# A change to a kernel

A Trainium2 kernel in raw Bass. Each change is traced through the code before it is run; then its result is given, and at the end why.

## The inputs

From the reference program:

~~~python
D_MODEL = 1024
BATCH = 1
SEQ = 512
DEPTH = 2
HEAD_DIM = 64
ATTN_W = D_MODEL // 2
N_Q_HEADS = ATTN_W // HEAD_DIM
N_KV_HEADS = N_Q_HEADS // 4
GQA_GROUP = N_Q_HEADS // N_KV_HEADS
KV_W = N_KV_HEADS * HEAD_DIM
CONV_W = D_MODEL // 4
CONV_HEADS = CONV_W // HEAD_DIM
CONV_K = 3
FFT_W = D_MODEL // 4
FFT_GROUP_DIM = 64
FFT_GROUPS = FFT_W // FFT_GROUP_DIM
MIX_W = ATTN_W + CONV_W + FFT_W
IN_SIZES = (ATTN_W, KV_W, KV_W, ATTN_W, CONV_W, CONV_W, CONV_W, CONV_W, FFT_W, FFT_W)
IN_W = sum(IN_SIZES)
GRID_W = 64
ROPE_THETA = 10000.0
ROPE_HALF = HEAD_DIM // 2
Q_BLOCK = 128
RMS_EPS = 1e-6
LN_EPS = 1e-5
DEEPNORM_ALPHA = (2 * DEPTH) ** 0.25
DEEPNORM_BETA = (8 * DEPTH) ** -0.25
ADA_SCALE = 0.1
N_EVEN = (DEPTH + 1) // 2
N_ODD = DEPTH // 2
D_FF = 2816
FFN_RES = 0.5
NORM_EPS = 1e-6
CHUNK = 64
CONV_W_2 = 4
GLA_HEADS = 4
GLA_DK = 64
GLA_DV = 128
GLA_LORA = 16
GLA_GATE_NORM = 16.0
GLA_QK = GLA_HEADS * GLA_DK
GLA_V = GLA_HEADS * GLA_DV
GDN_HEADS = 4
GDN_DK = 128
def setup_inputs(seed=0):
    out = dict(first_inputs(seed))
    for name, value in second_inputs(seed + 1).items():
        if name != "x":
            out[name + "_2"] = value
    return out
def setup_inputs(seed=0):
    import zlib
    import numpy as np
    out = dict(_drawn_inputs(seed))
    spreads = {}
    factors = {'b_ada': 4.133,
     'q_gain': 8.0,
     'k_gain': 8.0,
     'rwkv_a0_2': 3.509,
     'rwkv_k_k_2': 12.143,
     'rwkv_ln_w_2': 2.96,
     'rwkv_ln_b_2': 6.693,
     'lru_ba_2': 64.0,
     'lru_bx_2': 45.066,
     'lru_conv_b_2': 3.206}
    for name, (base, spread) in spreads.items():
        noise = np.random.default_rng([zlib.crc32(name.encode()), seed]).standard_normal(out[name].shape)
        drawn = base * np.exp(spread * noise) if base else spread * noise
        out[name] = __import__('jax').numpy.asarray(drawn.astype(out[name].dtype))
    for name, factor in factors.items():
        out[name] = (out[name] * factor).astype(out[name].dtype)
    return out
~~~

## The kernel

This version passes the check below. Parts that the changes do not touch are left out, as marked.

~~~python
from contextlib import ExitStack
import numpy as np
import concourse.bass as bass
from concourse import mybir
F32 = mybir.dt.float32
F32R = mybir.dt.float32r
ALU = mybir.AluOpType
ACT = mybir.ActivationFunctionType
AX_X = mybir.AxisListType.X
P = 128
D = 1024
T = 512
# ... lines 13 to 16 left out
CH = 64
# ... lines 18 to 26 left out
LEVELS = 6
# ... lines 28 to 77 left out
CSTS = [("ident", P), ("onesD", P), ("cos", T), ("sin", T), ("reset", T), ("incl", P), ("strict", P),
        *[(f"{m}c", CH) for m in ("ident", "incl", "strict", *[f"lev{b}" for b in range(LEVELS)])], ("hidec", CH), ("ones128", P), ("ones1", P),
# ... lines 80 to 93 left out
    def signal(step=None):
# ... lines 95 to 104 left out
def write_program(nc, known, x_in, w_k, w_d0, w_d1, w_shift, w_ada, c_in, vec_in, cst_in, small_in, dft_in, out):
    with ExitStack() as ctx:
# ... lines 107 to 122 left out
        GATE = sb("silu_gate", [P, 4, T])
# ... lines 124 to 128 left out
        STATE = sb("state", [P, 4 * P])
        NORM = sb("norm_columns", [P, 12])
        PS = [ctx.enter_context(nc.psum_tensor(f"bank{i}", [P, T], F32)) for i in range(8)]
# ... lines 132 to 148 left out
        pe_signal, pe_so_far, pe_done = step_counter("pe", sem("pe_steps"), known, seen)
        act_signal, act_so_far, act_done = step_counter("act", sem("act_steps"), known, seen)
        dve_signal, dve_so_far, dve_done = step_counter("dve", sem("dve_steps"), known, seen)
        def v(name, j=0):
            return VEC[:, VCOL[name] + j:VCOL[name] + j + 1]
        def cst(name, a=0, b=None):
            c, n = CCOL[name]
            return CST[:, c + a:c + (n if b is None else b)]
# ... lines 157 to 168 left out
        def col(tt, w=P):
# ... lines 170 to 205 left out
        for q, half in enumerate(HALVES):
            FFN_GROUPS += [("pair", q, p, w) for p in range(half) for w in range(2)]
# ... lines 208 to 231 left out
        LOWER, SCORE, STATE_KEPT = [tile(28), tile(29)], [tile(30), tile(31)], tile(27)
        DXS, DXT = [tile(25), tile(26)], [cst("cos"), cst("sin")]
        DNT, DNXS = [tile(9), tile(10)], [cst("sel"), STATE[:]]
# ... lines 235 to 247 left out
        KEYED = [tile(i) for i in (32, 33, 34, 35)]
        Z = [tile(40), tile(41), cst("sin"), cst("sel")]
        XS, XT = [tile(12), tile(22)], [tile(23), cst("cos")]
        NT, NXS = [GATE[:, 0, :], GATE[:, 1, :]], [GATE[:, 2, :], GATE[:, 3, :]]
# ... lines 252 to 254 left out
        def by_head(ap):
            return ap.rearrange("p (h c) -> p h c", c=CH)
        def mask_heads(name):
            return cst(name + "c").unsqueeze(1).broadcast_to([P, 8, CH])
# ... lines 259 to 330 left out
        def _(pe):
            def mm(o, lhsT, rhs, start=True, stop=True):
                return pe.matmul(o, lhsT, rhs, start=start, stop=stop, skip_group_check=True)
            def step(ins, *name):
                ins.then_inc(*pe_signal(name if len(name) > 1 else name[0]))
# ... lines 336 to 405 left out
            def spread(norm):
                pe.wait_ge(*dve_done("rstd", norm))
                for tt in range(TT):
                    ins = mm(PS[7][:, col(tt)], RSTD[:, 0, 4 + tt:5 + tt].broadcast_to([P, P]), cst("ident"))
# ... lines 410 to 415 left out
            def layer_norm(norm):
# ... lines 417 to 426 left out
                elif norm[0] == "ln":
# ... lines 428 to 439 left out
                    for tt in range(TT):
                        ins = mm(PS[6][:, col(tt)], NORM[:, 8 + tt:9 + tt].broadcast_to([P, P]), cst("ident"))
# ... lines 442 to 456 left out
            def token_major(name, t0, n, bank):
                for t in range(n):
                    pe.wait_ge(tile_copied, COPIED[name] + t0 + t + 1)
                    for tt in range(TT):
                        ins = pe.transpose(PS[bank + t][:, col(tt)], tile(t0 + t)[:, col(tt)], cst("ident"))
                    step(ins, "turn", name, t)
            def first_block(l):
# ... lines 464 to 503 left out
                def scores(p):
# ... lines 505 to 515 left out
                    step(ins, "score", l, p)
                def turn(p, s):
# ... lines 518 to 522 left out
                    for st in range(TT):
                        ins = pe.transpose(PS[4 + s][:, col(st)], probs(p, s)[:, col(st)], cst("ident"))
# ... lines 525 to 615 left out
            def ffn(f):
# ... lines 617 to 626 left out
                for q, half in enumerate(HALVES):
# ... lines 628 to 632 left out
                    for j in range(first, 2 * half):
# ... lines 634 to 640 left out
                    u0, n = UNIT0[f"down{f}{q}"], half // 2
                    for t in range(KT):
                        bank_free("down", q, t)
                        for part in range(2):
# ... lines 645 to 647 left out
                            for k in range(n):
# ... lines 649 to 651 left out
                                ins = product(o, wh[:, col(k)], wl[:, col(k)], HID[:, x, :], HID[:, 12 + x, :],
                                              x == 0, x == half - 1)
                            ins.then_inc(unit_used, 1)
                post_rms(f)
            def even_mixer():
# ... lines 657 to 675 left out
                def decay_inputs():
                    pe.wait_ge(*act_done("gate", 1))
                    pick = cst("ident", DA_ROW, DA_ROW + 64).rearrange("p (w x) -> p w x", w=2)[:, :, 0:4]
# ... lines 679 to 690 left out
                def turn_values(h):
# ... lines 692 to 694 left out
                    for tt in range(TT):
                        ins = pe.transpose(PS[5 + h % 2][:, col(tt)], tile(GV + h)[:, col(tt)], cst("ident"))
                    step(ins, "vtok", h)
                def turn_gla_keys():
                    for j in range(2):
                        pe.wait_ge(*dve_done("kdec", j))
                        for tt in range(TT):
                            ins = pe.transpose(PS[3 + j][:, col(tt)], tile(27 + j)[:, col(tt)], cst("ident"))
# ... lines 703 to 744 left out
                def turn_keys(h):
# ... lines 746 to 754 left out
                    for tt in range(TT):
                        ins = pe.transpose(bank[:, col(tt)], tile(DK + h)[:, col(tt)], cst("ident"))
# ... lines 757 to 765 left out
                def decay_rows(g):
# ... lines 767 to 769 left out
                    step(mm(PS[3 + g].rearrange("p (h c) -> p h c", c=CH), cst("ident"),
# ... lines 771 to 777 left out
                def spread_head(c, h):
                    for tt in range(TT):
                        ins = mm(PS[7][:, col(tt)], small(c)[:, 4 * tt + h:4 * tt + h + 1].broadcast_to([P, P]), cst("ident"))
# ... lines 781 to 801 left out
                                         tile(DK + h)[:, col(c, CH)], BIG[:, DK + h:DK + h + 5:4, col(c, CH)])
                        step(ins, "dkq", tt)
                def each_block():
                    for x in range(2):
# ... lines 806 to 830 stand in the diff
                        pe.wait_ge(*dve_done("dqk", h - 1))
                    else:
                        pe.wait_ge(*dve_done("glascaled", 2))
                    spread_head(C_EGC, h)
                def turn_delta_values(h):
                    pe.wait_ge(*(act_done("dvtok", h - 1) if h else dve_done("dqk", 3)))
                    pe.wait_ge(*act_done("dsilu", 8 + h))
                    for tt in range(TT):
                        ins = pe.transpose(PS[7][:, col(tt)], tile(DV + h)[:, col(tt)], cst("ident"))
# ... lines 840 to 849 left out
                        mm(PS[6][:, h * P + r:h * P + r + CH], STATE[:, col(h)], tile(DQ + h)[:, col(c, CH)],
                           start=(h == 0 and r == 0), stop=False)
                def solved(c):
                    tt, r = c // 2, slice(CH * (c % 2), CH * (c % 2) + CH)
# ... lines 854 to 861 stand in the diff
                    step(ins, "dx", c)
                def to_state(c):
                    tt, r = c // 2, slice(CH * (c % 2), CH * (c % 2) + CH)
                    pe.wait_ge(*act_done("dv", c))
# ... lines 866 to 873 left out
                def delta_squares(tt):
# ... lines 875 to 877 left out
                    for h in range(4):
                        at = 4 * tt + h
                        ins = mm(PS[3 if tt == 3 else 7][:, at:at + 1], DXS[tt % 2][:, col(h)], cst("ones128", 0, 1))
                    step(ins, "dms", tt)
                def delta_scale(tt):
# ... lines 883 to 885 left out
                    for h in range(4):
                        at = 4 * tt + h
                        ins = mm(ROW_BANK[tt][:, col(h)], small(C_RSTD)[:, at:at + 1].broadcast_to([P, P]), cst("ident"))
                    step(ins, "drows", tt)
                leading_units(u0, [dense_bank(name, j)[:] for j in range(LEAD)], name)
                for j in range(LEAD, U_SOLVE):
# ... lines 892 to 938 left out
                    elif j == 21:
                        gla_scale(2)
                    if j not in (15, 19):
                        part(j, 6 if j == 10 else 5 if j == 18 else 4, KT)
# ... lines 943 to 950 stand in the diff
                    nx(0, level)
                    nx(1, level)
                    if level % 2:
                        part(u, 4, 6)
# ... lines 955 to 1069 left out
            def rwkv():
# ... lines 1071 to 1082 left out
                def tokens(tt):
                    for q in TOKEN_ORDER[tt > 0]:
# ... lines 1085 to 1089 left out
                        for j in range(4):
                            ins = pe.transpose(PS[4 + q][:, col(j)], tile(base + j)[:, col(tt)], cst("ident"))
                        step(ins, "rtok", tt, q)
                def each_matrix():
                    for j in range(4):
                        for s in range(2):
                            for r in (0, CH):
                                yield j, s, r, hc(2 * j + s)
                def key_values(tt):
                    pe.wait_ge(*act_done("rtok", tt, 0))
                    pe.wait_ge(*dve_done("raak", tt))
# ... lines 1101 to 1132 stand in the diff
                    step(ins, "rw", tt)
                    if tt < 2:
                        pe.wait_ge(*act_done("rtok", 3, g))
                    else:
                        pe.wait_ge(*dve_done("ruc", 3))
                    for j, s, r, h in each_matrix():
                        ins = mm(PS[4 + g][r:r + CH, h], XT[g][r:r + CH, h], Z[tt][r:r + CH, h])
                    step(ins, "ru", tt)
# ... lines 1141 to 1146 left out
                    return ins
                def from_state(c):
                    if c == 0:
                        return
# ... lines 1151 to 1157 stand in the diff
                            f = slice(CH * s, CH * s + CH)
                            ins = mm(PS[4 + s][r:r + CH, col(j, CH)], tile(24 + j)[f, col(c, CH)], STATE[f, col(j, CH)])
                    step(ins, "rws", c)
                    pe.wait_ge(*pe_done("ryc", c - 1))
# ... lines 1162 to 1168 left out
                def to_state(c):
                    tt, r = c // 2, CH * (c % 2)
                    pe.wait_ge(*(dve_done("ruc", c) if c else act_done("ru", 0)))
# ... lines 1172 to 1228 left out
                for tt in range(1, TT):
                    matrices(tt)
                    key_values(tt - 1)
                    tokens(tt)
# ... lines 1233 to 1240 stand in the diff
                        nx(a, level)
                        nx(b, level)
                        if together:
                            from_state(c)
# ... lines 1245 to 1302 left out
        def _(act):
            def a(o, i, func, *name, bias=0.0, scale=1.0, chain=True, accum=None):
                extra = {} if accum is None else {"accum_out": accum}
                ins = nc.scalar.activation(o, i, func, bias=bias, scale=scale, **extra)
                ins.then_inc(*act_signal((name if len(name) > 1 else name[0]) if name else None))
                if chain:
                    act.wait_ge(*act_so_far())
# ... lines 1310 to 1313 left out
            def kept_rstd(norm):
                act.wait_ge(*pe_done("spread", norm))
                a(RSTD[:, 1, :], PS[7][:], ACT.Copy, "rstd", norm, chain=False)
# ... lines 1317 to 1325 left out
            def shifted_squares(k, l):
                act.wait_ge(*dve_done("xs", ("pln", l), k))
# ... lines 1328 to 1337 left out
            def following_norm(l):
# ... lines 1339 to 1344 left out
                a(NORM[:, 8:12], PS[0][:, 0:T:P], ACT.Copy, "mean", norm, chain=False)
                a(NORM[:, 0:4], PS[0][:, 0:T:P], ACT.Square, "off", norm, chain=False)
                variance_root(norm)
            def high(u):
# ... lines 1349 to 1354 left out
                nc.scalar.activation(WH[:, u % SPLIT, 0:w], RING[:, u % SLOTS, 0:w], ACT.Copy).then_inc(unit_high, 1)
            def split_tiles(name, source, after=None):
                for k in range(KT):
                    act.wait_ge(*(after or dve_done("t", name, k)))
                    a(H[:, k, :], source(k), ACT.Copy, "t", name, k, chain=False)
            def project(name, dest=None, scale=None):
                u0, c0 = UNIT0[name], COPIED[name]
                for j in range(COUNT[name]):
                    if dest is not None:
# ... lines 1364 to 1368 left out
                        nc.scalar.activation(tile(dest + j), dense_bank(name, j)[:], ACT.Copy,
                                             scale=1.0 if scale is None else scale(j)).then_inc(tile_copied, 1)
                    high(u0 + j + SPLIT)
                    if name.startswith("firstout"):
                        l = int(name[8])
                        if j == 4:
                            act.wait_ge(*pe_done("mean4", ("pln", l)))
                            a(tile(18), PS[6][:], ACT.Copy, "mean4", ("pln", l), scale=2.0, chain=False)
# ... lines 1377 to 1393 left out
            def pre_norm(name, w, after):
                for k in range(KT):
                    act.wait_ge(*after(k))
                    a(H[:, k, :], X[:, k, :], ACT.Copy, "t", name, k, scale=v("nw", w * 8 + k), chain=False)
                    a(tile(k), X[:, k, :], ACT.Square, "sq", name, k, chain=False)
            def turned(name, t0, n, bank):
                for t in range(n):
                    act.wait_ge(*pe_done("turn", name, t))
                    a(tile(t0 + t), PS[bank + t][:], ACT.Copy, "turn", name, t, chain=False)
            def first_block(l):
# ... lines 1404 to 1413 left out
                for j in range(K0, FILLING):
                    evict(j, ACT.Copy)
# ... lines 1416 to 1421 left out
                def turned_probs(p, s):
# ... lines 1423 to 1425 left out
                    a(BIG[:, 24 + 4 * s:28 + 4 * s, col(p % 4)], by_tt(PS[4 + s][:]), ACT.Copy, "pT", l, p, s, chain=False)
                def ft(tt):
                    act.wait_ge(*pe_done("ft", l, tt))
                    a(tile(TURNED_BY_FT[tt]), PS[6 + tt][:], ACT.Copy, "ft", l, tt, chain=False)
                def high_of_output(k):
                    act.wait_ge(*(dve_done("yattn", l, k) if k < 4 else dve_done("conv", l, k - 4) if k < 6 else
                                  dve_done("four", l, k - 6)))
                    a(H[:, k, :], tile(Y_FIRST[k]), ACT.Copy, "t", f"firstout{l}", k, chain=False)
                for p in range(PAIRS + 1):
                    if p % 2 == 0 and 2 <= p <= 12:
                        if p == 2:
                            act.wait_ge(*dve_done("rope", l, 4))
                        evict(FILLING + p // 2 - 1, ACT.Copy)
                    if p == 12:
                        act.wait_ge(*dve_done("conv", l, 1))
                        act.wait_ge(*pe_done("fmix", l))
                        a(GATE[:, 2, :], PS[6][:], ACT.Copy, "fmix", l, chain=False)
# ... lines 1443 to 1462 left out
            def ffn(f):
                for q, half in enumerate(HALVES):
# ... lines 1465 to 1469 left out
                    for p in range(half):
# ... lines 1471 to 1478 left out
                        a(HID[:, p, :], GATE[:, 2 + p % 2, :], ACT.Copy, "hidden", f, q, p, chain=False)
                    if q == 1:
                        root_table()
                    for t in range(KT):
# ... lines 1483 to 1485 left out
                        if q == 0:
                            act.wait_ge(unit_used, down + 2 * t + 2)
                            a(tile(24 + t), ffn_bank("down", 0, t)[:], ACT.Copy, "downed", f, 0, t, chain=False)
# ... lines 1489 to 1493 left out
            def even_mixer():
# ... lines 1495 to 1522 left out
                def turned_values(h):
                    act.wait_ge(*pe_done("vtok", h))
                    a(tile(GV + h), PS[5 + h % 2][:], ACT.Copy, "vtok", h, chain=False)
                def turned_gla_keys():
                    for j in range(2):
                        act.wait_ge(*pe_done("kdT", j))
                        a(tile(25 + j), PS[3 + j][:], ACT.Copy, "kdT", j, chain=False)
                def first_tap(j):
# ... lines 1531 to 1534 left out
                    a(tile(y), tile(EVEN_TILE[j]), ACT.Copy, "tap", t, scale=v("gdnconv", 36 + t), chain=False)
# ... lines 1536 to 1541 left out
                def turned_keys(h):
# ... lines 1543 to 1546 left out
                    for tt in range(TT):
                        a(GATE[:, h, col(tt)], bank[:, col(tt)], ACT.Copy, *(("kdec", h) if tt == TT - 1 else ()),
                          scale=small(C_KDEC)[:, 4 * tt + h:4 * tt + h + 1], chain=False)
                def gla_output(h):
                    act.wait_ge(*pe_done("o", "gla", h))
# ... lines 1552 to 1559 stand in the diff
                        a(tile(DV + h)[:, col(tt)], PS[7][:, col(tt)], ACT.Copy, *(("dvtok", h) if tt == TT - 1 else ()),
                          scale=small(C_KLEN)[:, 4 * tt + h:4 * tt + h + 1], chain=False)
                def silu_of(j):
                    act.wait_ge(tile_copied, c0 + j + 1)
                    a(tile(EVEN_TILE[j]), tile(EVEN_TILE[j]), ACT.Silu, "silu", j, chain=False)
                def solved(c):
                    tt, r = c // 2, slice(CH * (c % 2), CH * (c % 2) + CH)
                    act.wait_ge(*pe_done("dx", c))
                    a(BIG[r, DV:DV + 4, col(tt)], by_tt(PS[4][r, :]), ACT.Copy, "dv", c, chain=False)
                def output(tt):
# ... lines 1570 to 1572 left out
                    a(DXS[tt % 2], PS[6][:], ACT.Square, chain=False)
                    a(BIG[:, DQ:DQ + 4, col(tt)], by_tt(PS[6][:]), ACT.Copy, "dsq", tt, chain=False)
# ... lines 1575 to 1612 left out
                    if j == 18:
                        for g in range(2):
                            act.wait_ge(*dve_done("fade0", g))
                            a(FADE[g], FADE[g], ACT.Exp, "fade", g, chain=False)
# ... lines 1617 to 1628 stand in the diff
                        high(u0 + j + SPLIT)
                        if level == 5:
                            turned_delta_values(3)
                        silu_of(j)
# ... lines 1633 to 1646 left out
                def split(k):
                    act.wait_ge(*(dve_done("y", k) if k < 4 else dve_done("dscaled", 3)))
                    a(H[:, k, :], tile(Y_MIX[0][k]), ACT.Copy, "t", "mixout0", k, chain=False)
# ... lines 1650 to 1660 left out
            def odd_projection():
# ... lines 1662 to 1688 left out
                for j in range(N_ODD):
# ... lines 1690 to 1704 left out
                    else:
# ... lines 1706 to 1709 left out
                        a(tile(SHIFTED[j]), raw(j), ACT.Copy, "kept", j, scale=KEPT[:, SHIFTED[j]:SHIFTED[j] + 1],
# ... lines 1711 to 1754 left out
            def rwkv():
                for tt in range(TT):
                    if tt:
# ... lines 1758 to 1760 left out
                        a(Z[tt - 1], PS[4][:], ACT.Copy, "rz", tt - 1, chain=False)
                    else:
                        act.wait_ge(*dve_done("bonus", 3))
                    for q in TOKEN_ORDER[tt > 0]:
                        base = TOKENS[q][1]
                        act.wait_ge(*pe_done("rtok", tt, q))
                        a(BIG[:, base:base + 4, col(tt)], by_tt(PS[4 + q][:]), ACT.Copy, "rtok", tt, q, chain=False)
# ... lines 1768 to 1770 left out
                act.wait_ge(*pe_done("rz", 3))
                a(Z[3], PS[4][:], ACT.Copy, "rz", 3, chain=False)
                def output(tt):
                    act.wait_ge(*pe_done("ryc", 2 * tt + 1))
# ... lines 1775 to 1785 stand in the diff
                            a(BIG[:, 24:28, tt * P + CH * odd:tt * P + CH * odd + CH],
                              by_head(PS[2 * (tt % 2) + 1 - odd][:, 0:256]), ACT.Copy,
                              *(("rw", tt) if odd else ()), chain=False)
                        act.wait_ge(*pe_done("ru", tt))
                        a(Z[tt], PS[4 + tt % 2][:], ACT.Copy, "ru", tt, chain=False)
                def high_of_lru(k):
                    a(H[:, k, :], tile(Y_MIX[1][k]), ACT.Copy, "t", "mixout1", k, chain=False)
# ... lines 1793 to 1798 left out
                def high_of_output(tt):
                    act.wait_ge(*dve_done("rfinal", tt))
                    if tt < 3:
                        a(H[:, 4:8, col(tt)], BIG[:, 0:4, col(tt)], ACT.Copy, "ty", tt, chain=False)
                    else:
                        for j in range(4):
                            a(H[:, 4 + j, col(tt)], tile(j)[:, col(tt)], ACT.Copy, "t", "mixout1", 4 + j, chain=False)
# ... lines 1806 to 1826 left out
            for l in range(DEPTH):
                if l:
                    following_norm(l)
                else:
# ... lines 1831 to 1836 left out
                    for side in range(2):
                        act.wait_ge(*pe_done("modrow", side))
                        a(GATE[0:1, 2 + side, :], PS[side][0:1, :], ACT.Copy, "modrow", side, chain=False)
# ... lines 1840 to 1867 left out
        def _(dve):
            ve = nc.vector
            def d(ins, *name, chain=True, pair=False):
                ins.then_inc(*dve_signal((name if len(name) > 1 else name[0]) if name else None))
                steps, value = dve_so_far()
                if pair:
                    dve.wait_ge(steps, value - 1)
                elif chain:
                    dve.wait_ge(steps, value)
# ... lines 1877 to 1931 left out
            def residual_norm(l):
                norm = ("pln", l)
                d(ve.tensor_tensor(tile(15), X[:, 7, :], tile(18), ALU.subtract), "xs", norm, KT - 1)
# ... lines 1935 to 2048 left out
            def first_block(l):
# ... lines 2050 to 2108 left out
                for p in range(PAIRS + 1):
# ... lines 2110 to 2112 left out
                    if p < PAIRS:
                        dve.wait_ge(*pe_done("score", l, p))
# ... lines 2115 to 2146 left out
            def residual(l):
                norm = ("pln", l)
                def shifted(k):
                    d(ve.tensor_tensor(tile(8 + k), X[:, k, :], tile(18), ALU.subtract), "xs", norm, k, chain=False)
# ... lines 2151 to 2191 left out
            def ffn(f):
# ... lines 2193 to 2196 left out
                for q, half in enumerate(HALVES):
                    up, down = UNIT0[f"ffn{f}{q}"], UNIT0[f"down{f}{q}"]
                    for p in range(half):
# ... lines 2200 to 2226 left out
            def even_mixer():
# ... lines 2228 to 2262 left out
                def decay_rows():
                    for g in range(2):
                        d(ve.tensor_tensor(by_head(GC_ROWS[g]), two_tts(g, small(C_GC)), mask_heads("ident"), ALU.mult),
# ... lines 2266 to 2296 left out
                def fade_difference(g):
                    dve.wait_ge(*pe_done("gcrows", g))
                    d(ve.tensor_tensor(by_head(FADE[g]), by_head(PS[3 + g][:]), two_tts(g, small(C_GC)), ALU.subtract),
                      "fade0", g, chain=False)
                def fade_masked():
                    for g in range(2):
                        dve.wait_ge(*act_done("fade", g))
                        d(ve.tensor_tensor(by_head(FADE[g]), by_head(FADE[g]), two_tts(g, small(C_D)), ALU.mult), chain=(g == 1))
# ... lines 2305 to 2307 left out
                def key_products(tt):
                    dve.wait_ge(*pe_done("dkq", tt))
                    kq = PS[3 + tt].rearrange("p (h x c) -> p h x c", h=4, x=2)
                    at = slice(256 * (tt % 2), 256 * (tt % 2) + 256)
                    fade = by_head(FADE[tt // 2][:, at])
# ... lines 2313 to 2342 stand in the diff
                        d(ve.tensor_tensor(tile(x + h), tile(x + h), PS[7][:], ALU.mult), *(("dqk", h) if x == DQ else ()),
                          chain=False)
                def from_values(c):
                    tt, r = c // 2, slice(CH * (c % 2), CH * (c % 2) + CH)
# ... lines 2347 to 2382 left out
                for j in range(U_SOLVE):
# ... lines 2384 to 2417 left out
                        fade_masked()
                        query_lengths()
                        gla_scaled(0)
                    elif 20 <= j <= 21:
# ... lines 2422 to 2435 stand in the diff
                        scaled(U_SOLVE + level // 2)
                for c in range(NCH):
                    if c:
                        from_values(c)
# ... lines 2440 to 2613 left out
            def rwkv():
                dve.wait_ge(unit_used, UNIT0["mix1"] + N_ODD)
                for tt in range(TT):
# ... lines 2617 to 2629 left out
                    for s in range(2):
                        masked(by_head(GATE[:, tt, 256 * s:256 * s + 256]), 2 + s, 1, "strict", *(("raak", tt) if s else ()))
                    for s in range(2):
                        masked(by_head(KEYED[tt][:, 256 * s:256 * s + 256]), s, 1, "strict")
                    dve.wait_ge(*pe_done("rtok", tt, 2))
                    for s in range(2):
# ... lines 2636 to 2673 stand in the diff
                    tt, r = c // 2, slice(CH * (c % 2), CH * (c % 2) + CH)
                    dve.wait_ge(*act_done("ru", tt))
                    dve.wait_ge(*pe_done("rws", c))
                    for s in range(2):
                        z = Z[tt][r, 256 * s:256 * s + 256]
                        d(ve.tensor_tensor(z, z, PS[4 + s][r, 0:256], ALU.add), *(("ruc", c) if s else ()), chain=False)
                def new_state(c):
# ... lines 2681 to 2691 left out
                    if c < NCH - 2:
                        decay = STAT[:, 2, :].rearrange("p (j c) -> p j c", c=NCH)[:, :, c + 1:c + 2]
                        d(ve.tensor_tensor(by_head(STATE[:, 256:512]), by_head(STATE[:, 0:256]),
                                           decay.broadcast_to([P, 4, CH]), ALU.mult))
                low(UNIT0["mixout1"] + 3)
                for half in range(2):
# ... lines 2698 to 2716 stand in the diff
                      "h", "mixout1", k, chain=False)
                def group_norm(tt, stage):
                    y = BIG[:, 0:4, col(tt)]
                    if stage == 0:
# ... lines 2721 to 2803 left out
def _weights(a):
# ... lines 2805 to 2813 left out
    def ffn(i, j):
        at = 0
        for half, down in zip(HALVES, (down0, down1)):
            f = slice(at * P, (at + half) * P)
            g, u = _units(a["ffn_w_gate_2"][i, j][:, f]), _units(a["ffn_w_up_2"][i, j][:, f])
            k_units.append(np.stack([g, u], 1).reshape(2 * half, P, UNIT))
            w = a["ffn_w_down_2"][i, j][f].reshape(2, half // 2, P, KT, P)
            down.append(w.transpose(3, 0, 2, 1, 4).reshape(2 * KT, P, half // 2 * P))
            at += half
# ... lines 2823 to 2887 left out
def _constants():
# ... lines 2889 to 2893 left out
    half = 32
    inv_freq = (f32(1.0) / (f32(10000.0) ** (np.arange(0, half, 2, dtype=f32) / f32(half)))).astype(f32)
    row, column = np.arange(T) // 64, np.arange(T) % 64
    p = np.arange(P)
    position = np.where((p % 64 < half)[:, None], row, column).astype(f32)
# ... lines 2899 to 2909 left out
    put("ident", np.eye(P))
    put("incl", same & (query >= key))
    put("strict", same & (query > key))
    blocks = {name: out[0:CH, CCOL[name][0]:CCOL[name][0] + CH] for name in ("ident", "incl", "strict")}
# ... lines 2914 to 2920 stand in the diff
    put("onesD", 1.0 / D)
    put("ones128", 1.0 / P)
    put("ones1", 1.0)
    put("blk1", (key // 64 == query // 64))
# ... lines 2925 to 2973 left out
~~~

## The check

Each version is built for the chip and then run in the instruction-level simulator with its race detector on. The run must end, and the outputs must be finite and agree with the reference within bounds. A version can fail by a data race, a semaphore race, a deadlock, NaN or inf, wrong values, a read of memory that it has not written, or a refusal by the build. The simulator fills memory that was never written with NaN and refuses most reads of bytes that still belong to an earlier tile.

## Change 1, to the kernel above

~~~diff
--- before.py
+++ after.py
@@ -806,25 +806,23 @@
                         for h in range(4):
                             for r in (0, CH):
                                 yield r, dhead(x, h)
+                def to_sum(g):
+                    pe.wait_ge(*dve_done("dxt", g))
+                    pe.wait_ge(*dve_done("score", 3))
+                    for r in (0, CH):
+                        mm(PS[4 + 2 * g][r:r + CH, :], cst("identc")[r:r + CH, :], DXT[g][r:r + CH, :], stop=False)
                 def nx(g, b):
-                    if b:
-                        pe.wait_ge(*dve_done("dxs", g, b - 1))
-                    else:
-                        pe.wait_ge(*dve_done("dnT", g, 0))
-                        pe.wait_ge(*dve_done("score", 3))
+                    pe.wait_ge(*dve_done("dxs", g, b - 1))
                     for r, x in each_block():
-                        ins = mm(PS[3 + 2 * g][r:r + CH, x], DNT[g][r:r + CH, x],
-                                 DXS[g][r:r + CH, x] if b else cst("identc")[r:r + CH, :])
+                        ins = mm(PS[3 + 2 * g][r:r + CH, x], LOWER[g][r:r + CH, x], DXS[g][r:r + CH, x])
                     step(ins, "dnx", g, b)
                 def xnx(g, b):
-                    pe.wait_ge(*act_done("dnx", g, b))
-                    pe.wait_ge(*dve_done("dxt", g, b - 1))
-                    if b < LEVELS - 1:
-                        for r, x in each_block():
-                            ins = mm(PS[3 + 2 * g][r:r + CH, x], DXT[g][r:r + CH, x], DNXS[g][r:r + CH, x])
-                        step(ins, "dxs", g, b)
+                    pe.wait_ge(*dve_done("dnx", g, b))
+                    if b > 1:
+                        pe.wait_ge(*act_done("dxt", g, b - 1))
                     for r, x in each_block():
-                        ins = mm(PS[4 + 2 * g][r:r + CH, x], DNXS[g][r:r + CH, x], DXT[g][r:r + CH, x])
+                        ins = mm(PS[4 + 2 * g][r:r + CH, x], DNXS[g][r:r + CH, x], DXT[g][r:r + CH, x],
+                                 start=False, stop=(b == LEVELS - 1))
                     step(ins, "dxt", g, b)
                 def decay_query_key(h):
                     if h:
@@ -854,8 +852,8 @@
                     if c:
                         pe.wait_ge(*dve_done("dvv", c))
                     else:
-                        pe.wait_ge(*dve_done("dxt", 0, LEVELS - 1))
-                        pe.wait_ge(*dve_done("dxt", 1, LEVELS - 1))
+                        pe.wait_ge(*act_done("dxt", 0, LEVELS - 1))
+                        pe.wait_ge(*act_done("dxt", 1, LEVELS - 1))
                         pe.wait_ge(*act_done("dvtok", 3))
                     for h in range(4):
                         ins = mm(PS[4][r, col(h)], DXT[tt // 2][r, dhead(tt, h)], tile(DV + h)[r, col(tt)])
@@ -943,8 +941,8 @@
                     if j == LEAD:
                         rms_of(("pre", name), (tile(0), dve_done("sum", name)))
                 u = U_SOLVE
-                nx(0, 0)
-                nx(1, 0)
+                to_sum(0)
+                to_sum(1)
                 decay_query_key(0)
                 part(u, 0, 4)
                 for level in range(1, LEVELS):
@@ -1101,32 +1099,31 @@
                     for j, s, r, h in each_matrix():
                         ins = mm(PS[4][r:r + CH, h], GATE[r:r + CH, tt, h], token_head(8, tt, r, j, s))
                     step(ins, "rz", tt)
+                def to_sum(tt):
+                    g = tt % 2
+                    pe.wait_ge(*dve_done("xt", tt))
+                    if tt >= 2:
+                        pe.wait_ge(*act_done("rw", tt - 2))
+                    for r in (0, CH):
+                        mm(PS[2 * g + 1][r:r + CH, :], cst("identc")[r:r + CH, :], XT[g][r:r + CH, :], stop=False)
                 def nx(tt, b):
                     g = tt % 2
-                    if b:
-                        pe.wait_ge(*dve_done("xs", tt, b - 1))
-                    else:
-                        pe.wait_ge(*dve_done("nT", tt, 0))
-                        if tt >= 2:
-                            pe.wait_ge(*act_done("rw", tt - 2))
+                    pe.wait_ge(*dve_done("xs", tt, b - 1))
                     for j, s, r, h in each_matrix():
-                        ins = mm(PS[2 * g][r:r + CH, h], NT[g][r:r + CH, h],
-                                 XS[g][r:r + CH, h] if b else cst("identc")[r:r + CH, :])
+                        ins = mm(PS[2 * g][r:r + CH, h], KEYED[tt][r:r + CH, h], XS[g][r:r + CH, h])
                     step(ins, "nx", tt, b)
                 def xnx(tt, b):
                     g = tt % 2
-                    pe.wait_ge(*act_done("nx", tt, b))
-                    pe.wait_ge(*dve_done("xt", tt, b - 1))
-                    if b < LEVELS - 1:
-                        for j, s, r, h in each_matrix():
-                            ins = mm(PS[2 * g][r:r + CH, h], XT[g][r:r + CH, h], NXS[g][r:r + CH, h])
-                        step(ins, "xs", tt, b)
+                    pe.wait_ge(*dve_done("nx", tt, b))
+                    if b > 1:
+                        pe.wait_ge(*act_done("xt", tt, b - 1))
                     for j, s, r, h in each_matrix():
-                        ins = mm(PS[2 * g + 1][r:r + CH, h], NXS[g][r:r + CH, h], XT[g][r:r + CH, h])
+                        ins = mm(PS[2 * g + 1][r:r + CH, h], NXS[g][r:r + CH, h], XT[g][r:r + CH, h],
+                                 start=False, stop=(b == LEVELS - 1))
                     step(ins, "xt", tt, b)
                 def solve(tt):
                     g = tt % 2
-                    pe.wait_ge(*dve_done("xt", tt, LEVELS - 1))
+                    pe.wait_ge(*act_done("xt", tt, LEVELS - 1))
                     for j, s, r, h in each_matrix():
                         ins = mm(PS[2 * g + (r == 0)][CH * s:CH * s + CH, col(j, CH)], token_head(24, tt, r, j, s),
                                  XT[g][r:r + CH, h])
@@ -1151,7 +1148,9 @@
                     tt, r = c // 2, CH * (c % 2)
                     pe.wait_ge(*act_done("rw", tt))
                     pe.wait_ge(*dve_done("rstate", c - 1))
-                    if c == 4:
+                    if c == 1:
+                        pe.wait_ge(*act_done("ru", 1))
+                    elif c == 4:
                         pe.wait_ge(*act_done("ru", 3))
                     for j in range(4):
                         for s in range(2):
@@ -1233,8 +1232,8 @@
                 key_values(TT - 1)
                 for half in range(2):
                     a, b = 2 * half, 2 * half + 1
-                    nx(a, 0)
-                    nx(b, 0)
+                    to_sum(a)
+                    to_sum(b)
                     for level in range(1, LEVELS):
                         c = level - 1
                         together = half == 1 and c < 4
@@ -1552,8 +1551,8 @@
                     a(tile(GV + h), PS[3 + h][:], ACT.Copy, chain=False)
                     a(GSQ[h], PS[3 + h][:], ACT.Square, "glasq", h, chain=False)
                 def inverse_copy(g, level):
-                    act.wait_ge(*pe_done("dnx", g, level))
-                    a(DNXS[g], PS[3 + 2 * g][:], ACT.Copy, "dnx", g, level, chain=False)
+                    act.wait_ge(*(dve_done("dxs", g, level) if level < LEVELS - 1 else pe_done("dxt", g, level)))
+                    a(DXT[g], PS[4 + 2 * g][:], ACT.Copy, "dxt", g, level, chain=False)
                 def turned_delta_values(h):
                     act.wait_ge(*pe_done("dvtok", h))
                     for tt in range(TT):
@@ -1617,12 +1616,13 @@
                 silu_of(U_DZ)
                 silu_squares(U_DV + 3)
                 for level in range(1, LEVELS):
+                    if level == 5:
+                        turned_delta_values(1)
                     inverse_copy(0, level)
                     inverse_copy(1, level)
                     if level == 4:
                         turned_delta_values(0)
                     elif level == 5:
-                        turned_delta_values(1)
                         turned_delta_values(2)
                     if level % 2:
                         j = U_SOLVE + level // 2
@@ -1775,11 +1775,11 @@
                     a(BIG[:, 0:4, col(tt)], by_tt(PS[7][:]), ACT.Copy, "ry", tt, chain=False)
                 for half in range(2):
                     for level in range(1, LEVELS):
-                        for tt in (2 * half, 2 * half + 1):
-                            act.wait_ge(*pe_done("nx", tt, level))
-                            a(NXS[tt % 2], PS[2 * (tt % 2)][:], ACT.Copy, "nx", tt, level, chain=False)
                         if half == 1 and level in (3, 5):
                             output(level // 2 - 1)
+                        for tt in (2 * half, 2 * half + 1):
+                            act.wait_ge(*(dve_done("xs", tt, level) if level < LEVELS - 1 else pe_done("xt", tt, level)))
+                            a(XT[tt % 2], PS[2 * (tt % 2) + 1][:], ACT.Copy, "xt", tt, level, chain=False)
                     for tt in (2 * half, 2 * half + 1):
                         act.wait_ge(*pe_done("rw", tt))
                         for odd in range(2):
@@ -2313,30 +2313,18 @@
                     d(stt(by_head(LOWER[tt // 2][:, at]), kq[:, :, 0, :], -1.0, fade, ALU.mult, ALU.mult), chain=False)
                     d(ve.tensor_tensor(by_head(SCORE[tt // 2][:, at]), kq[:, :, 1, :], fade, ALU.mult), "score", tt,
                       chain=(tt == 3))
-                def level_mask(g, b):
-                    d(ve.tensor_tensor(by_head(DNT[g]), by_head(LOWER[g]), mask_heads(f"lev{b}"), ALU.mult), "dnT", g, b,
-                      chain=(b == 0))
                 def start_inverse(g):
-                    level_mask(g, 0)
-                    d(ve.tensor_tensor(by_head(DXT[g]), by_head(DNT[g]), mask_heads("ident"), ALU.add), "dxt", g, 0, chain=False)
-                def first_level(g):
-                    dve.wait_ge(*pe_done("dnx", g, 0))
-                    dve.wait_ge(*dve_done("dxt", g, 0))
-                    level_mask(g, 1)
-                    d(ve.tensor_tensor(by_head(DXS[g]), by_head(PS[3 + 2 * g][:]), mask_heads("ident"), ALU.add), "dxs", g, 0,
-                      chain=False)
-                def next_mask(g, b):
+                    d(ve.tensor_tensor(by_head(DNT[g]), by_head(LOWER[g]), mask_heads("lev0"), ALU.mult))
+                    d(ve.tensor_tensor(by_head(DXT[g]), by_head(DNT[g]), mask_heads("ident"), ALU.add), "dxt", g)
+                    d(ve.transpose(DXS[g], DXT[g]), "dxs", g, 0, chain=False)
+                def masked_product(g, b):
+                    dve.wait_ge(*pe_done("dnx", g, b))
+                    d(ve.tensor_tensor(by_head(DNXS[g]), by_head(PS[3 + 2 * g][:]), mask_heads(f"lev{b}"), ALU.mult),
+                      "dnx", g, b, chain=False)
+                def turned_sum(g, b):
                     if b < LEVELS - 1:
-                        dve.wait_ge(*pe_done("dnx", g, b))
-                        level_mask(g, b + 1)
-                def update(g, b):
-                    if b < LEVELS - 1:
-                        dve.wait_ge(*pe_done("dxs", g, b))
-                        dve.wait_ge(*dve_done("dxs", g, b - 1))
-                        d(ve.tensor_tensor(DXS[g], DXS[g], PS[3 + 2 * g][:], ALU.add), "dxs", g, b, chain=False)
-                    dve.wait_ge(*pe_done("dxt", g, b))
-                    dve.wait_ge(*dve_done("dxt", g, b - 1))
-                    d(ve.tensor_tensor(DXT[g], DXT[g], PS[4 + 2 * g][:], ALU.add), "dxt", g, b, chain=False)
+                        dve.wait_ge(*pe_done("dxt", g, b))
+                        d(ve.transpose(DXS[g], PS[4 + 2 * g][:]), "dxs", g, b, chain=False)
                 def decayed(h):
                     dve.wait_ge(*pe_done("rows", C_EGC, h))
                     for x in (DK, DQ):
@@ -2422,14 +2410,12 @@
                         gla_scaled(j - 19)
                     if j - 1 in EVEN_CONV:
                         taps(j - 1)
-                first_level(0)
-                first_level(1)
                 decayed(0)
                 for level in range(1, LEVELS):
-                    next_mask(0, level)
-                    next_mask(1, level)
-                    update(0, level)
-                    update(1, level)
+                    masked_product(0, level)
+                    masked_product(1, level)
+                    turned_sum(0, level)
+                    turned_sum(1, level)
                     if level <= 3:
                         decayed(level)
                     if level % 2:
@@ -2636,38 +2622,24 @@
                         at = slice(tt * P + CH * s, tt * P + CH * s + CH)
                         masked(BIG[:, 28:32, at], s, 0, "incl")
                         masked(BIG[:, 4:8, at], 2 + s, 0, "incl", *(("rmasked", tt) if s else ()))
-                def level_mask(tt, b):
-                    g = tt % 2
-                    d(ve.tensor_tensor(by_head(NT[g]), by_head(KEYED[tt]), mask_heads(f"lev{b}"), ALU.mult), "nT", tt, b,
-                      chain=(b == 0))
                 def start_inverse(tt):
                     g = tt % 2
                     dve.wait_ge(*(pe_done("ru", tt - 2) if tt >= 2 else pe_done("rz", 3)))
                     if tt < 2:
                         dve.wait_ge(*dve_done("rmasked", 3))
-                    level_mask(tt, 0)
-                    d(ve.tensor_tensor(by_head(XT[g]), by_head(NT[g]), mask_heads("ident"), ALU.add), "xt", tt, 0,
-                      chain=False)
-                def first_level(tt):
+                    d(ve.tensor_tensor(by_head(NT[g]), by_head(KEYED[tt]), mask_heads("lev0"), ALU.mult))
+                    d(ve.tensor_tensor(by_head(XT[g]), by_head(NT[g]), mask_heads("ident"), ALU.add), "xt", tt)
+                    d(ve.transpose(XS[g], XT[g]), "xs", tt, 0, chain=False)
+                def masked_product(tt, b):
                     g = tt % 2
-                    dve.wait_ge(*pe_done("nx", tt, 0))
-                    dve.wait_ge(*dve_done("xt", tt, 0))
-                    level_mask(tt, 1)
-                    d(ve.tensor_tensor(by_head(XS[g]), by_head(PS[2 * g][:]), mask_heads("ident"), ALU.add), "xs", tt, 0,
-                      chain=False)
-                def next_mask(tt, b):
-                    if b < LEVELS - 1:
-                        dve.wait_ge(*pe_done("nx", tt, b))
-                        level_mask(tt, b + 1)
-                def update(tt, b):
+                    dve.wait_ge(*pe_done("nx", tt, b))
+                    d(ve.tensor_tensor(by_head(NXS[g]), by_head(PS[2 * g][:]), mask_heads(f"lev{b}"), ALU.mult),
+                      "nx", tt, b, chain=False)
+                def turned_sum(tt, b):
                     g = tt % 2
                     if b < LEVELS - 1:
-                        dve.wait_ge(*pe_done("xs", tt, b))
-                        dve.wait_ge(*dve_done("xs", tt, b - 1))
-                        d(ve.tensor_tensor(XS[g], XS[g], PS[2 * g][:], ALU.add), "xs", tt, b, chain=False)
-                    dve.wait_ge(*pe_done("xt", tt, b))
-                    dve.wait_ge(*dve_done("xt", tt, b - 1))
-                    d(ve.tensor_tensor(XT[g], XT[g], PS[2 * g + 1][:], ALU.add), "xt", tt, b, chain=False)
+                        dve.wait_ge(*pe_done("xt", tt, b))
+                        d(ve.transpose(XS[g], PS[2 * g + 1][:]), "xs", tt, b, chain=False)
                 def add_state(c):
                     if c == 0:
                         return
@@ -2698,19 +2670,17 @@
                     a, b = 2 * half, 2 * half + 1
                     start_inverse(a)
                     start_inverse(b)
-                    first_level(a)
-                    first_level(b)
                     for level in range(1, LEVELS):
                         c = level - 1
                         together = half == 1 and c < 4
-                        next_mask(a, level)
-                        next_mask(b, level)
+                        masked_product(a, level)
+                        masked_product(b, level)
                         if together:
                             add_state(c)
-                        update(a, level)
+                        turned_sum(a, level)
                         if together:
                             new_state(c)
-                        update(b, level)
+                        turned_sum(b, level)
                 def low_of_lru(k):
                     dve.wait_ge(*act_done("t", "mixout1", k))
                     d(ve.tensor_tensor(H[:, KT + k, :], tile(Y_MIX[1][k]), H[:, k, :].bitcast(F32), ALU.subtract),
@@ -2914,7 +2884,7 @@
     for b in range(LEVELS):
         w = 1 << b
         level = (key // (2 * w) == query // (2 * w)) & (key // w % 2 == 0) & (query // w % 2 == 1)
-        blocks[f"lev{b}"] = level[0:CH, 0:CH]
+        blocks[f"lev{b}"] = level[0:CH, 0:CH] if b == 0 else level[0:CH, 0:CH].T
     for name, block in blocks.items():
         put(name + "c", np.concatenate([block, block], 0))
     put("hidec", np.where(p[:, None] % CH > np.arange(CH)[None, :], -1e30, 0.0))
~~~

### Trace

1. Hunks in order.
 - PE even: `to_sum(g)` is new and loads `PS[4+2g]`. `nx` reads `LOWER`. `xnx` keeps only the "dxt" product, with `start=False`.
 - PE `solved`: waits move from DVE to ACT "dxt". The call sites use `to_sum`.
 - PE rwkv: the same on `PS[2g+1]`, `PS[2g]`, `KEYED`, `XT`, `XS`, `NXS`. `from_state(1)` gains a wait on "ru" 1.
 - ACT even: copies `PS[4+2g]` to `DXT`, and `turned_delta_values(1)` moves earlier. ACT rwkv: copies to `XT`, and `output` moves earlier.
 - DVE even and rwkv: `start_inverse` also transposes into `DXS`/`XS`; `masked_product` and `turned_sum` are new, and the level-0 product is gone.
 - Constants: masks lev1 to lev5 are transposed, lev0 is not.

2. Algebra of `nx`. With `mm` = lhsT.T @ rhs, the old product was N_b X with N_b pre-masked. The new one is `LOWER.T @ X` = N X, masked afterwards. Does the later mask give the same thing? Before level b, X is block diagonal with blocks w = 2^b, so block (i,j) of N X is N_ij X_jj. The transposed level mask keeps whole w-blocks with rows (query) odd and columns (key) even. b=1: 2x2 blocks; b=3: 8x8; b=5: rows 32..63, columns 0..31. Equal to N_b X. Lev0 multiplies `LOWER` in [key, query] form, so it must stay unturned, and it does. Diagonal entries of `LOWER` fall in unselected blocks; since the old code multiplied them by zero masks, they had to be finite already.

3. `ve.transpose(DXS[g], DXT[g])`. The Trainium skill's VectorE page says this transposes 32x32 blocks independently, not a 64x64 head. Is `DXS` then wrong? It is needed for levels 1 to 5, after levels 0 to 4. After level 4 the blocks are 32 wide, and heads start at multiples of 64, so every nonzero block lies inside a 32x32 tile that keeps its place. Level 5 produces the 64-wide result, and `if b < LEVELS - 1:` skips the transpose there. Exact. The operand is [128, 512] fp32, one source from SBUF or PSUM and destination in SBUF; VectorE may read PSUM.

4. Accumulation. `to_sum` runs r=0 and r=64, each 64 partitions by 512 columns with `start=True`. By the Trainium skill's PSUM page, r=0 clears and sets quadrants 0,1 and r=64 quadrants 2,3, so neither disturbs the other. identc.T @ XT gives XT. Each `xnx` with `start=False` adds (N_b X).T X^T, which is the turned X N_b X. At b=1 the bank holds X_0^T plus the level-1 term, at b=5 the whole inverse. Could another `start=True` hit the bank between levels? Even: `nx` uses banks 3 and 5, `spread_head` and the value turns use 7. rwkv: `nx` uses 0 and 2, `from_state` 4 and 5, the y output 7. Dense `part` banks are not printed, but their sums also lived across the levels beside old writes to banks 3 to 6. The hardware allows mid-group reads when synchronised, and every product here goes through `mm` with `skip_group_check=True`.

5. First use of the sum banks. Even: key products filled `PS[3+tt]`, banks 3 to 6; `to_sum` waits `dve_done("score", 3)`, the last DVE read. rwkv tt 0,1: XT follows "rmasked" 3. For tt 2,3 the banks held "rw" of tt-2; the wait on `act_done("rw", tt - 2)` names the second ACT copy, after both banks were read. Closed.

6. Even steady state, g=0, b=2. PE `nx` waits "dxs" 1; DVE masks after `pe_done("dnx")`; PE `xnx` waits "dnx" 2 and ACT "dxt" 1; DVE transposes after PE "dxt" 2; ACT copies after DVE "dxs" 2. So DVE and ACT never read bank 4 together, PE writes only after ACT finished, and the DXT overwrite follows PE's reads. `DNXS` is rewritten only after `dnx` b+1, which PE completes after `xnx` b, as matmuls complete in order. Bank 3 is rewritten after "dxs", later than the DVE read of it. At b=1 no ACT copy exists, and `if b > 1` matches. At b=5 ACT waits PE "dxt" directly; `solved(0)` waits both ACT copies before bank 4 is reused.

7. `DXS` (tiles 25, 26) is now written in `start_inverse`, without the old wait on "dnx" 0. Could PE still read "kdT" there? `start_inverse(0)` needs `LOWER[0]`, hence `key_products(1)`, which waits `pe_done("dkq", 1)`. The dkq banks 3 and 4 held the GLA outputs, whose products precede on PE. The call place and the exact GLA order are left out, so this stays a small residue. In rwkv the transpose follows `pe_done("rz", 3)` or "ru" tt-2, after which no PE read of tiles 12 or 22 is outstanding. The chained "dxt"/"xt" write covers DVE's own read.

8. `LOWER` now lives until `nx(.,5)` instead of the DVE mask for level 5. No printed line writes tiles 28 or 29 in that interval. `KEYED` (32 to 35) likewise, unless an rtok base from the left-out `TOKENS` falls there. DVE no longer waits for PE "dxt" 5; would a write to STATE (`DNXS[1]`) overtake `xnx(1,5)`? The delta state lines are left out; the new state depends on values from `solved`, later on PE.

9. Deadlock, even. Does `xnx(L+1)` now wait on DVE work behind `decayed(L)` and `scaled`? Yes, through "dnx" L+1. `scaled` needs its unit complete before that; the old ACT `inverse_copy` at L+1 stood behind `silu_of(j)` for the same unit, so PE already completed it before `xnx(L+1)`. `decayed(L)` needs rows L on PE; `decay_query_key(0)` is before the loop, the other calls are left out. ACT at level 5: `turned_delta_values(1)` comes before the copies, so "dvtok" 1 does not stand behind their wait on PE "dxt" 5. No printed cycle.

10. Deadlock, rwkv half 1. DVE: masks, `add_state`, turn a, `new_state`, turn b. PE: `nx` twice, `from_state`, then the products. At level 3 the copy of b waits PE "xt" for b, which may sit behind `from_state(2)` needing bank 7 released by "ry" 0. `output(0)` is now ahead of the copies and needs only "ryc" 1, issued at level 2. Level 5: `output(1)` needs "ryc" 3 from level 4. No cycle.

11. Lost implicit ordering. Old PE waits on ACT "nx" (2,1) also proved ACT "ru" 1 done. `from_state(1)` writes banks 4 and 5 at level 2, before any ACT "xt" of half 1 has been waited for. `if c == 1: pe.wait_ge(*act_done("ru", 1))` restores it, and covers "ru" 0. `to_state(0)` waits "ru" 0 itself. For c=2, "rw" 1 and the earlier wait hold; c=4 waits "ru" 3. `ru` for tt≥2 waits "ruc" 3, after DVE's reads.

12. Half 1 restart: DVE writes `XT[0]` after `pe_done("ru", 0)`; that product followed `solve(0)`, which waited the ACT write of XT. `NT` has no PE reader any more, and `NXS` writes follow `nx`. `solve` overwrites both banks after ACT "xt" 5 and after DVE "nx" 5, which `xnx` waited. Closed.

13. Weighing: the riskiest new access is the earlier write of `DXS` over tiles 25 and 26, closed by the `dkq` wait that `LOWER` forces; next the bank 4/5 reuse, closed by the new "ru" 1 wait. The 32x32 transpose is exact because it stops before level 5. Left-out lines could hold a stale name or an ordering dependence. No fault follows from the printed lines; the forecast is a pass.

Verdict before the run: it passes the check (chance of passing: 83 in 100).

### Result

The version passed the check. It also gave the right result on a Trainium2 chip.

## Why change 1 passed

A near version failed with a data race:

~~~text
PsumBankConflict: PSUM bank conflict (core 0): PE WRITE(bank5) and the earlier Activation READ(bank5) both use PSUM bank 5, partitions 64-95, and nothing orders them: the earlier instruction is Activation instruction #1213 and engine PE is only synchronized with Activation instructions through #1212.
Prior Instruction I-17823 : ACT Activation wait:S[pe_steps]>=344 out=[dt.float32@work_set+20992:[[24576, 128], [1, 512]]] in=[dt.float32@bank5_set:[[512, 128], [1, 512]], 0, 1, 0] func=ActivationFunctionType.Copy  update:S[act_steps]++1
[cut]
~~~

From that version to this one:

~~~diff
--- before.py
+++ after.py
@@ -1149,5 +1149,7 @@
                     pe.wait_ge(*act_done("rw", tt))
                     pe.wait_ge(*dve_done("rstate", c - 1))
-                    if c == 4:
+                    if c == 1:
+                        pe.wait_ge(*act_done("ru", 1))
+                    elif c == 4:
                         pe.wait_ge(*act_done("ru", 3))
                     for j in range(4):
@@ -1774,9 +1776,9 @@
                 for half in range(2):
                     for level in range(1, LEVELS):
+                        if half == 1 and level in (3, 5):
+                            output(level // 2 - 1)
                         for tt in (2 * half, 2 * half + 1):
                             act.wait_ge(*(dve_done("xs", tt, level) if level < LEVELS - 1 else pe_done("xt", tt, level)))
                             a(XT[tt % 2], PS[2 * (tt % 2) + 1][:], ACT.Copy, "xt", tt, level, chain=False)
-                        if half == 1 and level in (3, 5):
-                            output(level // 2 - 1)
                     for tt in (2 * half, 2 * half + 1):
                         act.wait_ge(*pe_done("rw", tt))
~~~

The easiest break is the reuse of banks 4 and 5. In half 1, `from_state(1)` has c = 1, so r = 64, and it writes `PS[4 + s][r:r + CH, ...]`. ACT's `a(Z[tt], PS[4 + tt % 2][:], ACT.Copy, "ru", tt, ...)` reads bank 5 for tt = 1.

The kernel before the change was protected indirectly. `xnx(2, 1)` waited `act_done("nx", 2, 1)`, a copy that ACT queues after "ru" 1. The new `xnx` waits on DVE for "nx" and asks ACT for "xt" only `if b > 1`, so no printed PE wait covers "ru" 1 before `from_state(1)` at level 2. The added `pe.wait_ge(*act_done("ru", 1))` does.

The near version lacks it. Its message names a PE write and an Activation read of bank 5, partitions 64-95, with ACT ordered only through #1212. The read #1213 writes work_set+20992 = 41 × 512, which is tile 41, or `Z[1]`: the "ru" 1 copy. The PE instruction is not named, but it is likely the s = 1 product of `from_state(1)`.

The deciding rule is in the message and also on the Trainium skill's PSUM page: two engines on one bank and quadrant need an order. That page says an overlap on the chip raises a collision error. The near version on a chip: not run.

The trace in hindsight. The forecast was right. Step 11 decided it: it found that ACT "nx" (2,1) used to prove "ru" 1, and that the new wait restores this. The near run confirms that danger.

Step 13 ranked tiles 25 and 26 above banks 4 and 5; step 7 had left the GLA order on PE as a residue, and the pass settles it for the simulator's schedule. Steps 9 and 10 rested on left-out PE calls, including where "ryc" 1 and 3 are issued. Step 8 rested on the unprinted `TOKENS` and delta state lines, step 4 on unprinted `part` banks. The pass settles those doubts too for this build. Steps 2 to 4, on masks, 32x32 transposes and accumulation, agree with the right values.

To carry over. When a change moves a copy from one engine to another or drops a wait, list every earlier instruction on that engine's queue that the old wait also covered, and check that each later reuse of those PSUM banks is still ordered after them.
